# Loading and transposing the norm gain and the shift and scale biases at the start of the kernel

A Trainium2 kernel in Tile, reviewed for correctness before it was run.

## The reference

~~~python
import jax, jax.numpy as jnp
from jax import lax
import numpy as np
D_MODEL = 2048
BATCH = 1
SEQ = 256
DEPTH = 1
N_MIXERS = 2
EXPAND = 2
BRANCH_WIDTH = EXPAND * D_MODEL
SC_WIDTH = 3
LRU_CONV_WIDTH = 4
LRU_HEAD_DIM = 256
LRU_HEADS = BRANCH_WIDTH // LRU_HEAD_DIM
RGLRU_C = 8.0
N_CONV_LAYERS = (DEPTH + 1) // N_MIXERS
N_LRU_LAYERS = DEPTH // N_MIXERS
EPS = 1e-6
kernel_name = "hybrid_shortconv_rglru_adaln"
def rmsnorm(x, g):
    xf = x.astype(jnp.float32)
    y = xf * lax.rsqrt(jnp.mean(xf * xf, axis=-1, keepdims=True) + EPS)
    return (y * g.astype(jnp.float32)).astype(x.dtype)
def adaln(h, c, w, b):
    mod = jnp.einsum('bd,df->bf', jax.nn.silu(c), w) + b
    shift, scale, gate = jnp.split(mod, 3, axis=-1)
    h = h * (1.0 + scale[:, None, :]) + shift[:, None, :]
    return h, gate
def causal_depthwise_conv(u, w):
    width, e = w.shape
    rhs = w[:, None, :].astype(u.dtype)
    return lax.conv_general_dilated(
        u, rhs, window_strides=(1,), padding=[(width - 1, 0)],
        dimension_numbers=('NWC', 'WIO', 'NWC'), feature_group_count=e)
def short_conv_mixer(h, w_in, conv_w, w_out):
    proj = jnp.einsum('bsd,de->bse', h, w_in)
    b_gate, c_gate, v, g = jnp.split(proj, 4, axis=-1)
    u = causal_depthwise_conv(c_gate * v, conv_w)
    y = b_gate * u * jax.nn.silu(g)
    return jnp.einsum('bse,ed->bsd', y, w_out)
def _linear_recurrence_combine(left, right):
    a_l, b_l = left
    a_r, b_r = right
    return a_l * a_r, a_r * b_l + b_r
def rglru_mixer(h, w_in, conv_w, conv_b, w_a, b_a, w_x, b_x, lam, w_out):
    proj = jnp.einsum('bsd,de->bse', h, w_in)
    v, g = jnp.split(proj, 2, axis=-1)
    v = causal_depthwise_conv(v, conv_w) + conv_b
    bsz, seq, e = v.shape
    n_heads, head_dim = w_a.shape[0], w_a.shape[1]
    vh = v.reshape(bsz, seq, n_heads, head_dim)
    r = jax.nn.sigmoid(jnp.einsum('bshi,hij->bshj', vh, w_a) + b_a).reshape(bsz, seq, e)
    i = jax.nn.sigmoid(jnp.einsum('bshi,hij->bshj', vh, w_x) + b_x).reshape(bsz, seq, e)
    log_a = -RGLRU_C * r.astype(jnp.float32) * jax.nn.softplus(-lam.astype(jnp.float32))
    a = jnp.exp(log_a)
    norm_mult = jnp.sqrt(-jnp.expm1(2.0 * log_a))
    b = norm_mult * (i * v).astype(jnp.float32)
    _, hs = lax.associative_scan(_linear_recurrence_combine, (a, b), axis=1)
    y = hs.astype(h.dtype) * jax.nn.silu(g)
    return jnp.einsum('bse,ed->bsd', y, w_out)
def setup_inputs(seed: int = 0) -> dict:
    key = jax.random.key(seed)
    ks = jax.random.split(key, 24)
    D, E, H, Dh = D_MODEL, BRANCH_WIDTH, LRU_HEADS, LRU_HEAD_DIM
    nA, nB = N_CONV_LAYERS, N_LRU_LAYERS
    f32 = jnp.float32
    n = lambda k, shape, s: jax.random.normal(k, shape, f32) * s
    x = jax.random.normal(ks[0], (BATCH, SEQ, D), f32)
    c = jax.random.normal(ks[1], (BATCH, D), f32)
    norm_g = 1.0 + n(ks[2], (DEPTH, D), 0.02)
    ada_w = n(ks[3], (DEPTH, D, 3 * D), 0.5 * D ** -0.5)
    ada_b = n(ks[4], (DEPTH, 3 * D), 0.02)
    sc_w_in = n(ks[5], (nA, D, 4 * E), D ** -0.5)
    sc_conv_w = n(ks[6], (nA, SC_WIDTH, E), SC_WIDTH ** -0.5)
    sc_w_out = n(ks[7], (nA, E, D), E ** -0.5)
    lru_w_in = n(ks[8], (nB, D, 2 * E), D ** -0.5)
    lru_conv_w = n(ks[9], (nB, LRU_CONV_WIDTH, E), LRU_CONV_WIDTH ** -0.5)
    lru_conv_b = n(ks[10], (nB, E), 0.02)
    lru_w_a = n(ks[11], (nB, H, Dh, Dh), Dh ** -0.5)
    lru_b_a = n(ks[12], (nB, H, Dh), 0.02)
    lru_w_x = n(ks[13], (nB, H, Dh, Dh), Dh ** -0.5)
    lru_b_x = n(ks[14], (nB, H, Dh), 0.02)
    a_pow_c = jax.random.uniform(ks[15], (nB, E), f32, minval=0.9, maxval=0.999)
    a0 = a_pow_c ** (1.0 / RGLRU_C)
    lru_lambda = jnp.log(a0) - jnp.log1p(-a0)
    lru_w_out = n(ks[16], (nB, E, D), E ** -0.5)
    final_g = 1.0 + n(ks[17], (D,), 0.02)
    return {
        "x": x, "c": c, "norm_g": norm_g, "ada_w": ada_w, "ada_b": ada_b,
        "sc_w_in": sc_w_in, "sc_conv_w": sc_conv_w, "sc_w_out": sc_w_out,
        "lru_w_in": lru_w_in, "lru_conv_w": lru_conv_w, "lru_conv_b": lru_conv_b,
        "lru_w_a": lru_w_a, "lru_b_a": lru_b_a, "lru_w_x": lru_w_x, "lru_b_x": lru_b_x,
        "lru_lambda": lru_lambda, "lru_w_out": lru_w_out, "final_g": final_g,
    }
def reference(x, c, norm_g, ada_w, ada_b, sc_w_in, sc_conv_w, sc_w_out,
              lru_w_in, lru_conv_w, lru_conv_b, lru_w_a, lru_b_a, lru_w_x, lru_b_x,
              lru_lambda, lru_w_out, final_g):
    for layer in range(DEPTH):
        j = layer // N_MIXERS
        h = rmsnorm(x, norm_g[layer])
        h, gate = adaln(h, c, ada_w[layer], ada_b[layer])
        if layer % N_MIXERS == 0:
            y = short_conv_mixer(h, sc_w_in[j], sc_conv_w[j], sc_w_out[j])
        else:
            y = rglru_mixer(h, lru_w_in[j], lru_conv_w[j], lru_conv_b[j],
                            lru_w_a[j], lru_b_a[j], lru_w_x[j], lru_b_x[j],
                            lru_lambda[j], lru_w_out[j])
        x = x + gate[:, None, :] * y
    return rmsnorm(x, final_g)
_drawn_inputs = setup_inputs
def setup_inputs(seed=0):
    import zlib
    import numpy as np
    out = dict(_drawn_inputs(seed))
    spreads = {}
    factors = {'norm_g': 5.944, 'ada_b': 2.767, 'final_g': 2.829}
    for name, (base, spread) in spreads.items():
        noise = np.random.default_rng([zlib.crc32(name.encode()), seed]).standard_normal(out[name].shape)
        drawn = base * np.exp(spread * noise) if base else spread * noise
        out[name] = __import__('jax').numpy.asarray(drawn.astype(out[name].dtype))
    for name, factor in factors.items():
        out[name] = (out[name] * factor).astype(out[name].dtype)
    return out
~~~

## The kernel before

This version passed the check below.

~~~python
from contextlib import ExitStack, contextmanager
import concourse.bass as bass
import concourse.tile as tile
from concourse import mybir
from concourse._compat import with_exitstack
from concourse.masks import make_identity
F32 = mybir.dt.float32
F32R = mybir.dt.float32r
AF = mybir.ActivationFunctionType
ALU = mybir.AluOpType
P = 128
D = 2048
E = 4096
T = 256
KT = D // P
NCT = E // P
TT = T // P
EPS = 1e-6
CT = 4
NCH = 4
NS = CT * NCH
ADA = [2] * 8
QUARTERS = (1, 2, 3, 0)
SLOT = 2048
ASLOT = 1024
NSLOT = KT // CT + 4 * NCH
LOAD = 0.19
ALOAD = 1.55
PRODUCTS = 0.343
VBLOCK = 0.143
VPIECE = 1.5
VSUM = 1.22
SBLOCK = 0.119
SCOPY = 1.03
SSEED = 2.05
WLAG = 6.0
ALAG = 9.0
WAHEAD = 14.0
AAHEAD = 6.0
RAW0 = 22.9
FIRST = 24.0
ISSUE_US = 2.0
EARLY_US = 2.0
CONV_AT = 44
LOAD_US = 2.65
PIECE_US = 1.47
PRODUCT_US = 0.1133
HI_US = 1.9
LO_US = 2.28
SUM_US = 1.5
STALL_US = 0.4
AHEAD_US = 3.0
ADD_US = 1.22
COPY_US = 1.03
TURN_US = 0.5
PE_TURNS = (2, 4)
TOTAL_US = 2.95
FOLD_US = 0.75
FEATURE_US = 0.5
SHARE = 1.5
PACE = (0, 0, 0, 1, 3, 2, 2, 2, 2, 1)
def plan():
    steps, ready = [], [0.0] * ADA[0]
    done = {}
    pieces = [(sum(ADA[:g]), nk, i) for g, nk in enumerate(ADA) if g for i in range(4 * nk)]
    load, pe, dve, act = 0.0, 4.0, 0.0, 0.0
    burst = SLOT // P
    credit = 0.0
    def ada():
        nonlocal load, dve
        piece = pieces.pop(0)
        load = max(load, dve - AAHEAD) + ALOAD
        dve = max(dve, load + 2.0) + VPIECE
        if piece[2] == 4 * piece[1] - 1:
            ready.extend([dve + ALAG] * piece[1])
        return piece
    def products(n, need):
        nonlocal load, pe, dve, act, credit
        between = []
        load = max(load, pe - WAHEAD)
        pe = max(pe, need, load + min(n, burst) * LOAD + WLAG) + n * PRODUCTS
        for s0 in range(0, n, burst):
            sn = min(burst, n - s0)
            load += sn * LOAD
            act = max(act, load + 2.0) + sn * SBLOCK
            dve = max(dve, load + 2.0) + sn * VBLOCK
            credit += SHARE * sn / burst
            between.append([])
            while pieces and credit >= 1.0:
                credit -= 1.0
                between[-1].append(ada())
        return between
    order = [((ch, ch + 1), q) for ch in range(0, NCH, 2) for q in QUARTERS]
    new = [((0,), QUARTERS[0]), ((1,), QUARTERS[0])] + order[1:]
    while new or any(k < KT for k in done.values()):
        before = []
        hi = sum(r <= pe for r in ready)
        if new:
            p = new.pop(0)
            k0 = done[p] = 0
            if p not in order:
                del done[p]
                done[order[0]] = hi
        else:
            old = [p for p in order if done[p] < KT]
            p = old[0] if hi == KT else min(old, key=lambda p: done[p])
            k0 = done[p]
            while hi == k0:
                while len(ready) == hi:
                    before.append(ada())
                    credit -= 1.0
                pe = max(pe, ready[hi])
                hi = sum(r <= pe for r in ready)
        between = products((hi - k0) * CT * len(p[0]), ready[hi - 1])
        hows = []
        for _ in p[0]:
            seed = k0 > 0 and (act < dve or pieces and hi > 8)
            if k0 == 0:
                act += SCOPY
            elif seed:
                act += SSEED
            else:
                dve += VSUM
            hows.append(seed)
        steps.append((before, *p, k0, hi, hows, between))
        if p in order:
            done[p] = hi
    blocks = [b for step in steps for b in step[-1]][: len(PACE)]
    some = [piece for b in blocks for piece in b]
    for b, n in zip(blocks, PACE):
        b[:], some = some[:n], some[n:]
    blocks[-1].extend(some)
    return steps
@with_exitstack
def short_conv_layer(ctx: ExitStack, tc: tile.TileContext, x, c, norm_g, ada_w, ada_b, w_in, conv_w, w_out, final_g, out):
    nc = tc.nc
    PSUM = bass.MemoryType.PSUM
    line = ctx.enter_context(tc.tile_pool(name="line", bufs=1, side="right"))
    line.tile([P, 56], F32, tag="line", name="line")
    const = ctx.enter_context(tc.tile_pool(name="const", bufs=1))
    const.tile([P, 32], F32, tag="line0", name="line0")
    adap = ctx.enter_context(tc.tile_pool(name="adap", bufs=2))
    wpool = ctx.enter_context(tc.tile_pool(name="wpool", bufs=2))
    drams = ctx.enter_context(tc.tile_pool(name="drams", bufs=2, space=bass.MemoryType.DRAM))
    psum = ctx.enter_context(tc.tile_pool(name="psum", bufs=3, space=PSUM))
    hpool = ctx.enter_context(tc.tile_pool(name="hpool", bufs=1, side="right"))
    line2 = ctx.enter_context(tc.tile_pool(name="line2", bufs=1, side="right"))
    line2.tile([P, 48], F32, tag="line2", name="line2")
    slots = ctx.enter_context(tc.tile_pool(name="slots", bufs=NSLOT, side="right"))
    n_banks = [0]
    def in_turn():
        n_banks[0] += 1
        return f"mm{n_banks[0] % 3}"
    def slot(shape, name, dtype=F32):
        return slots.tile(shape, dtype, tag="slot", name=name)
    def raw_tile(name):
        return wpool.tile([P, SLOT], F32, tag="raw", name=name, bufs=3)
    after = mybir.DependencyInfo(mybir.DependencyClass.NoSync, mybir.DependencyReason.DATA)
    @contextmanager
    def in_order():
        traced = nc.cur_bb.bb.instructions
        n = len(traced)
        yield
        last = {}
        for ins in list(traced[n:]):
            if ins.engine in last:
                tc.add_manual_dep(ins, last[ins.engine], after, reason="in order")
            last[ins.engine] = ins.name
        ended.update(last)
    @contextmanager
    def behind(last, advance=False):
        traced = nc.cur_bb.bb.instructions
        n = len(traced)
        yield
        for ins in list(traced[n:]):
            if ins.engine in last:
                tc.add_manual_dep(ins, last[ins.engine], after, reason="behind")
        if advance:
            last.update((ins.engine, ins.name) for ins in list(traced[n:]) if ins.engine in last)
    @contextmanager
    def later(n):
        now = tc.cur_priority
        tc.cur_priority = now + n
        yield
        tc.cur_priority = now
    def first_load(raw, k):
        col = QUARTERS[0] * E
        nc.sync.dma_start(raw[:, k * CT * P : (k + 1) * CT * P], w_in[0, k * P : (k + 1) * P, col : col + CT * P])
    ended = {}
    pinned = ctx.enter_context(ExitStack())
    pinned.enter_context(in_order())
    rows1 = const.tile([P, P], F32, tag="rows1", name="rows1")
    rows2 = const.tile([96, P], F32, tag="rows2", name="rows2")
    HX = D // 2
    GIVE = 300
    IDLE = (2, 2, 3, 2, 2, 2, 1, 1)
    xt = [[slot([P, HX], f"x{t}{dh}") for dh in range(2)] for t in range(TT)]
    for t in range(TT):
        for dh in range(2):
            nc.sync.dma_start(xt[t][dh], x[t * P : (t + 1) * P, dh * HX : (dh + 1) * HX])
    nc.scalar.dma_start(rows1[64:80, :], c.rearrange("o (k p) -> (o k) p", p=P))
    adas = ada_w[0].rearrange("(k p) (s f) -> p k s f", p=P, s=3)
    NK0 = ADA[0]
    first_ada = []
    for n in range(KT // 4):
        at = wpool.tile([P, SLOT], F32, tag=("lo", "hi")[n % 2], name="at0", bufs=3)
        at = at.rearrange("p (k s f) -> p k s f", k=4, s=2)
        if n == 0:
            wpool.tile([P, 32], F32, tag="line3", name="line3", bufs=1)
        for j, kk in ((0, 2), (2, 2)) if n < 3 else ((0, 2), (2, 1), (3, 1)):
            for s in range(2):
                nc.sync.dma_start(at[:, j : j + kk, s, :], adas[:, 4 * n + j : 4 * n + j + kk, s, 0 : NK0 * P])
        first_ada.extend(at[:, i] for i in range(4))
    raw0 = slot([P, NK0 * CT * P], "raw0")
    for k in range(NK0):
        first_load(raw0, k)
    ident = const.tile([P, P], F32, tag="ident", name="ident")
    make_identity(nc, ident)
    nc.gpsimd.dma_start(rows1[0:16, :], norm_g.rearrange("o (k p) -> (o k) p", p=P))
    nc.gpsimd.dma_start(rows1[16:48, :], ada_b[0:1, 0 : 2 * D].rearrange("o (k p) -> (o k) p", p=P))
    ones_e = const.tile([P, P], F32R, tag="ones", name="ones")
    ones = ones_e.bitcast(F32)
    nc.vector.memset(ones, 1.0)
    eps_t = const.tile([P, 1], F32, tag="eps", name="eps_t")
    nc.vector.memset(eps_t, EPS)
    vec = const.tile([P, 64], F32, tag="vec", name="vec")
    cw = const.tile([P, 96], F32, tag="cw", name="cw")
    silu_c = const.tile([P, KT], F32, tag="silu", name="silu_c")
    def turn(rows, lo, n, dst):
        tp = psum.tile([P, 512], F32, tag="sm", name="tp_v", bufs=2)[:, : n - lo]
        nc.tensor.transpose(tp, rows[lo:n, :], ident[lo:n, lo:n])
        if dst is not None:
            nc.vector.tensor_copy(dst, tp)
        return tp
    turned = [psum.tile([P, CT, T], F32, tag=in_turn(), bufs=1, name="tp_x") for _ in range(3)]
    ones_r = slot([P, 2 * T], "ones_r", F32R)
    nc.vector.memset(ones_r.bitcast(F32), 1.0)
    def idle(n, where):
        for _ in range(IDLE[n]):
            both = ones_r.bitcast(F32) if n < 3 else ones_r
            nc.tensor.matmul(where[:, 0:2, :], both[:, 0:P], both, start=True, stop=True, skip_group_check=True)
    warm = const.tile([P, 1], F32, tag="warm", name="warm")
    silu = nc.scalar.activation(silu_c, turn(rows1, 64, 80, None), AF.Silu)
    root = nc.scalar.activation(warm, eps_t, AF.Sqrt)
    tc.add_manual_dep(root.ins, silu.ins.name, after, reason="one change of table")
    idle(0, turned[2])
    gT = vec[:, 0:16]
    b_shift = vec[:, 16:32]
    b_scale1 = vec[:, 32:48]
    b_both = vec[:, 16:48].rearrange("p (s k) -> p s k", s=2)
    by_block = rows1[:, 0:16]
    side = rows1[0:32, 16:80].rearrange("p (g b) -> p g b", g=4)
    total = rows1[0:32, 16:48]
    total_t = rows1[0:32, 80:112]
    sh_sc = const.tile([P, KT // 2, 2], F32, tag="shsc", name="sh_sc")
    idle(1, turned[2])
    idle(2, turned[2])
    tp_v = turn(rows1, 0, 48, None)
    ssq = const.tile([P, 2, TT], F32, tag="ssq", name="ssq")
    rstd = const.tile([P, TT], F32, tag="rstd", name="rstd")
    junk = hpool.tile([P, TT, HX], F32, tag="big", name="junk")
    for t in range(TT):
        for dh in range(2):
            if t == 0:
                sq = nc.scalar.activation(junk[:, t], xt[t][dh], AF.Square, accum_out=ssq[:, dh, t : t + 1])
                tc.add_manual_dep(sq.ins, root.ins.name, after, reason="one change of table")
            else:
                nc.vector.scalar_tensor_tensor(
                    out=junk[:, t], in0=xt[t][dh], scalar=1.0, in1=xt[t][dh], op0=ALU.mult, op1=ALU.mult,
                    accum_out=ssq[:, dh, t : t + 1],
                )
    nc.vector.tensor_tensor(out=rstd, in0=ssq[:, 0, :], in1=ssq[:, 1, :], op=ALU.add)
    nc.scalar.activation(rstd, rstd, AF.Sqrt, bias=eps_t, scale=1.0 / D)
    nc.vector.reciprocal(rstd, rstd)
    hT = hpool.tile([P, KT, 2 * T], F32R, tag="big", name="hT")
    hh_ = hT[:, :, 0:T]
    hl_ = hT[:, :, T : 2 * T]
    xs = [slot([P, CT, T], f"xs{j}") for j in range(KT // CT)]
    def scaled_x(j):
        c = slice(j % 2 * CT * P, (j % 2 + 1) * CT * P)
        for t in range(TT):
            xp = xt[t][j // 2][:, c]
            nc.scalar.activation(xp, xp, AF.Copy, scale=rstd[:, t : t + 1])
    def turn_x(tp, j):
        for i in range(CT):
            c = slice((j % 2 * CT + i) * P, (j % 2 * CT + i + 1) * P)
            for t in range(TT):
                nc.tensor.transpose(tp[:, i, t * P : (t + 1) * P], xt[t][j // 2][:, c], ident)
    shift = const.tile([P, KT], F32, tag="shift", name="shift")
    scale = const.tile([P, KT], F32, tag="scale", name="scale")
    def features(k, sc, sh, whole):
        hf = xs[k // CT][:, k % CT, :]
        nc.scalar.activation(hh_[:, k], hf, AF.Identity, bias=sh, scale=sc)
        nc.vector.tensor_scalar(out=whole, in0=hf, scalar1=sc, scalar2=sh, op0=ALU.mult, op1=ALU.add)
        nc.vector.tensor_tensor(out=hl_[:, k], in0=whole, in1=hh_[:, k].bitcast(F32), op=ALU.subtract)
    def split(raw, n, lo_tag="lo"):
        hi = wpool.tile([P, SLOT], F32R, tag="hi", name="hi", bufs=3)
        lo = wpool.tile([P, SLOT], F32R, tag=lo_tag, name="lo", bufs=3)
        nc.scalar.copy(hi[:, :n], raw[:, :n])
        last_low[0] = nc.vector.tensor_tensor(
            out=lo[:, :n], in0=raw[:, :n], in1=hi[:, :n].bitcast(F32), op=ALU.subtract
        )
        return hi, lo
    last_low = [None]
    ON_PE = (7, 11, 13, 15)
    sums0 = [psum.tile([P, 2, 2 * P], F32, tag="sm", name="sum0", bufs=2)[:, :, 0:P] for _ in range(NK0)]
    gv0 = adap.tile([P, 2, 2 * P], F32, tag="gv", name="gv0")[:, :, 0 : NK0 * P]
    def sum0(k, f, rows, cols):
        for s in range(2):
            nc.tensor.matmul(
                sums0[f][:, s, :], rows[:, s, f * P : (f + 1) * P], cols,
                start=k == ON_PE[0] and s == 0, stop=k is None, skip_group_check=True,
            )
    def sum_of(n, f):
        k = ON_PE[n]
        sum0(k, f, first_ada[k], silu_c[:, k : k + 1].to_broadcast([P, P]))
    def sum0_of(n):
        for f in range(NK0):
            sum_of(n, f)
    for k in range(KT):
        c_k = silu_c[:, k : k + 1]
        if k == 0:
            nc.vector.tensor_scalar_mul(gv0, first_ada[k], c_k)
        elif k not in ON_PE:
            nc.vector.scalar_tensor_tensor(out=gv0, in0=first_ada[k], scalar=c_k, in1=gv0, op0=ALU.mult, op1=ALU.add)
    scaled_x(0)
    scaled_x(1)
    nc.scalar.copy(vec[:, 0:48], tp_v)
    turn_x(turned[0], 0)
    nc.scalar.copy(xs[0], turned[0])
    scaled_x(2)
    nc.vector.tensor_scalar_add(b_scale1, b_scale1, 1.0)
    turn_x(turned[1], 1)
    idle(3, turned[2])
    sum0_of(0)
    scaled_x(3)
    nc.scalar.copy(xs[1], turned[1])
    turn_x(turned[2], 2)
    nc.scalar.copy(xs[2], turned[2])
    turned.append(psum.tile([P, CT, T], F32, tag=in_turn(), bufs=1, name="tp_x"))
    idle(4, turned[3])
    turn_x(turned[3], 3)
    nc.scalar.copy(xs[3], turned[3])
    for k in range(NK0):
        nc.scalar.activation(xs[0][:, k, :], xs[0][:, k, :], AF.Copy, scale=gT[:, k : k + 1])
    tp_idle = psum.tile([P, CT, T], F32, tag=in_turn(), bufs=1, name="tp_idle")
    sum0_of(1)
    idle(5, tp_idle)
    sum0_of(2)
    idle(6, tp_idle)
    for f in range(NK0):
        sum_of(3, f)
        sum0(None, f, gv0, ones)
    idle(7, tp_idle)
    hi0 = wpool.tile([P, SLOT], F32R, tag="hi", name="hi", bufs=3)
    lo0 = wpool.tile([P, SLOT], F32R, tag="lo", name="lo", bufs=3)
    w = CT * P
    def first_sums(k):
        nc.vector.tensor_tensor(out=sh_sc[:, k], in0=sums0[k][:, :, 0], in1=b_both[:, :, k], op=ALU.add)
    def first_parts(k):
        c = slice(k * w, (k + 1) * w)
        nc.scalar.copy(hi0[:, c], raw0[:, c])
        nc.vector.tensor_tensor(out=lo0[:, c], in0=raw0[:, c], in1=hi0[:, c].bitcast(F32), op=ALU.subtract)
    first_sums(0)
    first_parts(0)
    first_sums(1)
    features(0, sh_sc[:, 0, 1:2], sh_sc[:, 0, 0:1], gv0[:, 0])
    first_parts(1)
    features(1, sh_sc[:, 1, 1:2], sh_sc[:, 1, 0:1], gv0[:, 1])
    def taps(ct, u, cv):
        for i in range(2):
            nc.vector.scalar_tensor_tensor(
                out=u[:, 1 + i : T], in0=cv[:, 0 : T - 1 - i], scalar=cw[:, 32 - 32 * i + ct : 33 - 32 * i + ct],
                in1=u[:, 1 + i : T], op0=ALU.mult, op1=ALU.add,
            )
    def conv(ct, u, cv):
        nc.scalar.activation(u, cv, AF.Copy, scale=cw[:, 64 + ct : 65 + ct])
        taps(ct, u, cv)
    def split_y(dst, y):
        nc.scalar.copy(dst[:, :, 0, :], y)
        nc.vector.tensor_tensor(out=dst[:, :, 1, :], in0=y, in1=dst[:, :, 0, :].bitcast(F32), op=ALU.subtract)
    acc = {}
    sums = {}
    def ada_load(k0, nk, piece):
        w = nk * P
        kk = ASLOT // (2 * w)
        j = piece * kk
        at = adap.tile([P, ASLOT], F32, tag="at", name="at", bufs=4)
        at4 = at.rearrange("p (k s f) -> p k s f", k=kk, s=2)
        for s in range(2):
            nc.sync.dma_start(at4[:, :, s, :], adas[:, j : j + kk, s, k0 * P : k0 * P + w])
        return at4
    def ada_sums(k0, nk, piece, at4):
        if piece == 0:
            sums[k0] = adap.tile([P, 2, 2 * P], F32, tag="gv", name="gv")
        gv = sums[k0][:, :, 0 : nk * P]
        kk = ASLOT // (2 * nk * P)
        for i in range(kk):
            k = piece * kk + i
            c_k = silu_c[:, k : k + 1]
            if k == 0:
                nc.vector.tensor_scalar_mul(gv, at4[:, i], c_k)
            else:
                nc.vector.scalar_tensor_tensor(out=gv, in0=at4[:, i], scalar=c_k, in1=gv, op0=ALU.mult, op1=ALU.add)
    def block_sums(gv):
        tp = psum.tile([P, 512], F32, tag="sm", name="tp_g", bufs=2)
        nc.vector.transpose(tp, gv)
        nc.vector.reduce_sum(by_block, tp.rearrange("p (b j) -> p b j", j=32), axis=mybir.AxisListType.X)
        for g in range(4):
            nc.vector.tensor_copy(out=side[:, g, :], in_=by_block[32 * g : 32 * g + 32, :])
    def ada_turn(k0, nk):
        tp = psum.tile([P, 4, P], F32, tag="sm", name="tp_g", bufs=2)
        gv = sums[k0][:, :, 0 : nk * P]
        for o in range(2 * nk):
            nc.tensor.transpose(tp[:, o, :], gv[:, o // nk, (o % nk) * P : (o % nk + 1) * P], ident)
        return tp
    def ada_total(k0, nk, tp):
        if tp is not None:
            gs = const.tile([P, 2, nk], F32, tag="gs", name="gs", bufs=2)
            nc.vector.reduce_sum(gs.rearrange("p s k -> p (s k)"), tp, axis=mybir.AxisListType.X)
            return gs[:, 0], gs[:, 1]
        block_sums(sums[k0].rearrange("p s f -> p (s f)"))
        gs = const.tile([P, 2, nk], F32, tag="gs", name="gs", bufs=2)
        for g in range(4):
            nc.vector.reduce_sum(
                gs[32 * g : 32 * g + 32], side.rearrange("p g (s k b) -> p b s k g", s=2, k=nk)[:, g], axis=mybir.AxisListType.X
            )
        return gs[:, 0], gs[:, 1]
    opener = [None]
    def product(dst, hi, lo, k, i, begins, left, ends):
        w, h = ((hi, hh_), (hi, hl_), (lo, hh_))[i]
        mm = last_mm[0] = nc.tensor.matmul(dst, w, h[:, k], start=begins and left, stop=ends, skip_group_check=True)
        if begins and left:
            opener[0] = mm
        elif begins:
            tc.add_manual_dep(mm.ins, opener[0].ins.name, after, reason="the bank's flags are cleared first")
    def chunk_products(bank, hi, lo, o0, k, k0, k1, seed=False, late=False):
        begins = k == k0 and not seed
        terms = [(m, i) for i in (0, 2, 1) for m in range(CT)] if late else [(m, i) for m in range(CT) for i in range(3)]
        for m, i in terms:
            o = slice(o0 + m * P, o0 + (m + 1) * P)
            product(bank[:, m, :], hi[:, o], lo[:, o], k, i, begins and i == 0, m % 2 == 0, k == k1 - 1 and (m, i) == terms[-1])
    last_mm = [None]
    def opening_products(bank, hi, lo, w, o0, s0, sk, k1):
        terms = [(i, m, t) for ts in ((0, 1), (2,)) for i in range(sk) for m in range(CT) for t in ts]
        for i, m, t in terms:
            o = slice(i * w + o0 + m * P, i * w + o0 + (m + 1) * P)
            k = s0 + i
            product(
                bank[:, m, :], hi[:, o], lo[:, o], k, t, k == 0 and t == 0, m % 2 == 0,
                k == k1 - 1 and (i, m, t) == terms[-1],
            )
    def keep(ch, q, k0, bank, seed=False):
        if k0 == 0 or seed:
            if k0 == 0:
                acc[ch, q] = slot([P, CT, T], f"acc{ch}{q}")
            nc.scalar.copy(acc[ch, q], bank)
        else:
            nc.vector.tensor_tensor(out=acc[ch, q], in0=bank, in1=acc[ch, q], op=ALU.add)
    flat = []
    for n, (before, chs, q, k0, k1, seeds, between) in enumerate(plan()):
        assert not before
        w = len(chs) * CT * P
        for s0, some in zip(range(k0, k1, SLOT // w), between):
            flat.append((n, chs, q, k0, k1, seeds, w, s0, min(SLOT // w, k1 - s0), some))
    N = len(flat)
    todo = [item for b, block in enumerate(flat) for item in [("w", b)] + [("a", p) for p in block[-1]]][1:]
    raws, parted = {}, {0: (hi0, lo0)}
    waiting, turning, totals, whole_sums, scaled = [], [], [], [], []
    banks = {}
    clock = dict(dma=RAW0, pe=FIRST, dve=RAW0 - ISSUE_US, act=FIRST)
    ready = [NK0]
    ys = []
    mixing = []
    whole = [0] * NCH
    def spend(engine, us, since=0.0):
        clock[engine] = max(clock[engine], since) + us
        return clock[engine]
    last_load = [None]
    def issue():
        while todo:
            free = [i for i, (kind, item) in enumerate(todo) if not held(kind, item)]
            if not free or free[0] and todo[free[0]][0] == "a":
                return
            kind, item = todo.pop(free[0])
            if kind == "w":
                _, chs, q, _, _, _, w, s0, sk, _ = flat[item]
                n = sk * w
                col = q * E + chs[0] * CT * P
                raws[item] = raw_tile("raw_s")
                last_load[0] = nc.sync.dma_start(
                    raws[item][:, :n].rearrange("p (k f) -> p k f", k=sk),
                    w_in[0, s0 * P : (s0 + sk) * P, col : col + w].rearrange("(k p) f -> p k f", p=P),
                )
                raws[item, "at"] = spend("dma", LOAD_US * n / SLOT, clock["dve"] + ISSUE_US)
            else:
                at4 = ada_load(*item)
                waiting.append((item, at4, spend("dma", PIECE_US, clock["dve"] + ISSUE_US)))
    def held(kind, item):
        return item > 3 and item - 3 not in parted if kind == "w" else len(waiting) == 4
    def halves(b, n):
        return [slice(0, n // 2), slice(n // 2, n)] if b == 2 else [slice(0, n)]
    def high(b):
        _, _, _, _, _, _, w, _, sk, _ = flat[b]
        n = sk * w
        while b not in raws:
            sum_one()
        hi = wpool.tile([P, SLOT], F32R, tag="hi", name="hi", bufs=3)
        for h in halves(b, n):
            nc.scalar.copy(hi[:, h], raws[b][:, h])
        spend("act", HI_US * n / SLOT, raws.pop((b, "at")))
        return hi, n, clock["act"]
    def low(b, hi, n, at):
        lo = wpool.tile([P, SLOT], F32R, tag="lo", name="lo", bufs=3)
        raw = raws.pop(b)
        for h in halves(b, n):
            nc.vector.tensor_tensor(out=lo[:, h], in0=raw[:, h], in1=hi[:, h].bitcast(F32), op=ALU.subtract)
        parted[b] = hi, lo
        spend("dve", LO_US * n / SLOT, at)
        issue()
    def sum_one():
        (k0, nk, piece), at4, at = waiting.pop(0)
        ada_sums(k0, nk, piece, at4)
        spend("dve", SUM_US, at)
        if piece == 4 * nk - 1:
            turning.append((k0, nk, clock["dve"]))
        issue()
    def sum_some(end, stall):
        while waiting and waiting[0][2] <= clock["dve"] + stall and max(clock["dve"], waiting[0][2]) + SUM_US <= end:
            sum_one()
    def turn_sums(by):
        while turning and turning[0][0] in PE_TURNS and turning[0][2] <= by:
            k0, nk, _ = turning.pop(0)
            totals.append((k0, nk, ada_turn(k0, nk), clock["pe"]))
    def total_sums():
        while totals:
            k0, nk, tp, at = totals.pop(0)
            while waiting and max(clock["dve"], waiting[0][2]) + SUM_US <= at + STALL_US:
                sum_one()
            whole_sums.append((k0, nk, ada_total(k0, nk, tp)))
            spend("dve", FOLD_US, at)
        while turning and turning[0][0] not in PE_TURNS:
            k0, nk, _ = turning.pop(0)
            whole_sums.append((k0, nk, ada_total(k0, nk, None)))
            spend("dve", TOTAL_US)
    def all_scales():
        while whole_sums:
            k0, nk, (sums_shift, sums_scale) = whole_sums.pop(0)
            ks = slice(k0, k0 + nk)
            nc.vector.tensor_tensor(out=scale[:, ks], in0=sums_scale, in1=b_scale1[:, ks], op=ALU.add)
            nc.vector.tensor_tensor(out=scale[:, ks], in0=scale[:, ks], in1=gT[:, ks], op=ALU.mult)
            nc.vector.tensor_tensor(out=shift[:, ks], in0=sums_shift, in1=b_shift[:, ks], op=ALU.add)
            spend("dve", STALL_US)
            scaled.append((k0, nk))
    def all_features():
        while scaled:
            k0, nk = scaled.pop(0)
            for k in range(k0, k0 + nk):
                features(k, scale[:, k : k + 1], shift[:, k : k + 1], sums[k0][:, k - k0])
            ready[0] = k0 + nk
            spend("act", nk * FEATURE_US)
            spend("dve", 2 * nk * FEATURE_US)
    def get_ready(k):
        while ready[0] < k:
            while not turning and not totals and not whole_sums and not scaled:
                issue()
                sum_one()
            turn_sums(clock["dve"])
            total_sums()
            all_scales()
            all_features()
    passes = {block[0]: block for block in flat}
    def open_bank(n, j):
        _, chs, q, _, _, seeds, _, _, _, _ = passes[n]
        banks[n, j] = psum.tile([P, CT, T], F32, tag=in_turn(), bufs=1, name="mm_s")
        if seeds[j]:
            nc.scalar.copy(banks[n, j], acc[chs[j], q])
            spend("act", COPY_US)
    def close_bank(n, j):
        _, chs, q, k0, k1, seeds, _, _, _, _ = passes[n]
        ch = chs[j]
        keep(ch, q, k0, banks[n, j], seeds[j])
        spend(*(("act", COPY_US) if k0 == 0 or seeds[j] else ("dve", ADD_US)), clock["pe"])
        whole[ch] += k1 == KT
        if k1 == KT and whole[ch] == 4:
            for h in range(0, CT, 2):
                mixing.extend(mixed(ch, h))
    def mixed(ch, h):
        cq, vq, gq, bq = (acc[ch, q][:, h : h + 2, :] for q in QUARTERS)
        cts = [(j, ch * CT + h + j) for j in range(2)]
        def taken():
            nc.vector.tensor_tensor(out=cq, in0=cq, in1=vq, op=ALU.mult)
            nc.scalar.activation(gq, gq, AF.Silu)
            for j, ct in cts:
                nc.scalar.activation(vq[:, j, :], cq[:, j, :], AF.Copy, scale=cw[:, 64 + ct : 65 + ct])
        def turned():
            for j, ct in cts:
                taps(ct, vq[:, j, :], cq[:, j, :])
            nc.vector.tensor_tensor(out=gq, in0=gq, in1=bq, op=ALU.mult)
            nc.vector.tensor_tensor(out=vq, in0=vq, in1=gq, op=ALU.mult)
            ys.append(slot([P, 2, 2, T], f"y{len(ys)}", F32R))
            nc.scalar.copy(ys[-1][:, :, 0, :], vq)
        def low():
            nc.vector.tensor_tensor(out=ys[-1][:, :, 1, :], in0=vq, in1=ys[-1][:, :, 0, :].bitcast(F32), op=ALU.subtract)
        return [(SUM_US / 2, taken), (2 * SUM_US, turned), (SUM_US / 2, low)]
    def mix_some(end):
        while mixing and clock["dve"] + mixing[0][0] <= end:
            us, do = mixing.pop(0)
            do()
            spend("dve", us)
    issue()
    clock["dve"] = FIRST
    low(1, *high(1))
    open_bank(0, 0)
    ended_pass = None
    for b, (n, chs, q, k0, k1, seeds, w, s0, sk, _) in enumerate(flat):
        us = sk * len(chs) * CT * 3 * PRODUCT_US
        begin, end = clock["pe"], clock["pe"] + us
        last = s0 + sk == k1
        for e in ("dve", "act"):
            clock[e] = max(clock[e], begin)
        early = b + 2 < N and raws.get((b + 2, "at"), begin) > begin - EARLY_US
        for closing in (early, not early):
            if closing:
                if ended_pass is not None:
                    close_bank(ended_pass, len(passes[ended_pass][1]) - 1)
                    ended_pass = None
            else:
                far = b + 2 < N and raws.get((b + 2, "at"), begin) > begin + us / len(chs)
                nxt = b + 2 < N and not far and high(b + 2)
        get_ready(s0 + sk)
        if nxt:
            sum_some(nxt[2] + STALL_US, HI_US)
            if not turning or turning[0][0] not in PE_TURNS:
                low(b + 2, *nxt)
                nxt = None
        if last and n + 1 in passes:
            open_bank(n + 1, 0)
            if len(chs) == 1 and len(passes[n + 1][1]) == 2:
                open_bank(n + 1, 1)
        adds = last and len(chs) == 2 and k0 > 0 and not seeds[0]
        sum_some(begin + us / len(chs), STALL_US)
        total_sums()
        hi, lo = parted.pop(b)
        parted[b] = None
        for j in range(len(chs)):
            bank = banks[n, j]
            if b == 0:
                for k in range(NK0):
                    chunk_products(bank, hi, lo, k * w, k, k0, k1, late=True)
            elif k0 == 0 and b + j < 4:
                opening_products(bank, hi, lo, w, j * CT * P, s0, sk, k1)
            else:
                for i in range(sk):
                    chunk_products(bank, hi, lo, i * w + j * CT * P, s0 + i, k0, k1, seeds[j])
            if j == 0:
                clock["pe"] = begin + us / len(chs)
                turn_sums(clock["pe"] - TURN_US)
                if last and len(chs) == 2:
                    close_bank(n, 0)
                    if n + 1 in passes:
                        open_bank(n + 1, 1)
                total_sums()
                all_scales()
                all_features()
                if far:
                    nxt = high(b + 2)
                    sum_some(nxt[2] + STALL_US, HI_US)
                if nxt:
                    low(b + 2, *nxt)
                sum_some(end + AHEAD_US, STALL_US)
                mix_some(end + AHEAD_US)
        clock["pe"] = end
        if last:
            ended_pass = n
        if ready[0] == KT:
            pinned.close()
        if b == CONV_AT:
            load = nc.sync.dma_start(rows2[:, :], conv_w.rearrange("w (k p) -> (w k) p", p=P))
            tc.add_manual_dep(load.ins, last_load[0].ins.name, after, reason="behind this piece's load")
            turn(rows2, 0, 96, cw)
    close_bank(ended_pass, len(passes[ended_pass][1]) - 1)
    for us, do in mixing:
        do()
    ys.extend(slot([P, 2, 2, T], f"y{j}", F32R) for j in range(len(ys), NCT // 2))
    gates = [slot([P, 2, 512], f"gate{j}") for j in range(2)]
    zs = [slot([P, 2, 2, T], f"z{j}") for j in range(2)]
    for j in range(2):
        nc.sync.dma_start(
            gates[j].rearrange("p a f -> p (a f)"),
            ada_b[0:1, 2 * D + j * 1024 : 2 * D + (j + 1) * 1024].partition_broadcast(P),
        )
    def gate(dc):
        return gates[dc // 2][:, dc % 2, :]
    gate_todo = [(dc, j) for dc in range(4) for j in range(0, KT, 2)]
    gate_held, gate_whole = [], []
    gacc = [None]
    def gate_piece():
        if not gate_todo:
            return
        dc, j = gate_todo.pop(0)
        at = adap.tile([P, ASLOT], F32, tag="at", name="at_g", bufs=4)
        at3 = at.rearrange("p (k f) -> p k f", k=2)
        load = nc.sync.dma_start(at3, adas[:, j : j + 2, 2, dc * 512 : (dc + 1) * 512])
        tc.add_manual_dep(load.ins, last_load[0].ins.name, after, reason="behind this piece's load")
        gate_held.append((dc, j, at3))
    def gate_sums(add=False):
        if not (gate_whole if add else gate_held):
            return
        traced = nc.cur_bb.bb.instructions
        n = len(traced)
        with later(GIVE):
            if add:
                gate_add()
            else:
                gate_summed(*gate_held.pop(0))
        for ins in list(traced[n:]):
            if ins.engine == last_low[0].ins.engine:
                tc.add_manual_dep(ins, last_low[0].ins.name, after, reason="behind the low part of the next piece")
    def gate_summed(dc, j, at3):
        if j == 0:
            gacc[0] = adap.tile([P, 512], F32, tag="gv", name="gacc")
        ga = gacc[0]
        for i in range(2):
            s = silu_c[:, j + i : j + i + 1]
            if j + i == 0:
                nc.vector.tensor_scalar_mul(ga, at3[:, i, :], s)
            else:
                nc.vector.scalar_tensor_tensor(out=ga, in0=at3[:, i, :], scalar=s, in1=ga, op0=ALU.mult, op1=ALU.add)
        if j + 2 == KT:
            block_sums(ga)
            nc.vector.reduce_sum(total_t[:, 0:16], side.rearrange("p g b -> p b g"), axis=mybir.AxisListType.X)
            nc.vector.transpose(total, total_t)
            row = drams.tile([512], F32, tag="row", name="row")
            nc.gpsimd.dma_start(row.rearrange("(b i) -> b i", b=16), total[0:16, :])
            whole = adap.tile([P, 512], F32, tag="gv", name="gate_w")
            nc.gpsimd.dma_start(whole, row.partition_broadcast(P))
            gate_whole.append((dc, whole, n_piece))
    def gate_add():
        dc, whole, _ = gate_whole.pop(0)
        nc.vector.tensor_tensor(out=gate(dc), in0=whole, in1=gate(dc), op=ALU.add)
    KP = 8
    n_piece = 0
    for ct in range(NS, NCT, 2):
        for q in QUARTERS:
            bank = psum.tile([P, CT, T], F32, tag=in_turn(), bufs=1, name="mm_b")[:, 0:2]
            col = q * E + ct * P
            for kp in range(0, KT, KP):
                raw = raw_tile("raw")
                last_load[0] = nc.sync.dma_start(
                    raw.rearrange("p (k f) -> p k f", k=KP),
                    w_in[0, kp * P : (kp + KP) * P, col : col + 2 * P].rearrange("(k p) f -> p k f", p=P),
                )
                hi, lo = split(raw, SLOT)
                for m in range(2):
                    for i in range(KP):
                        k = kp + i
                        o = slice((i * 2 + m) * P, (i * 2 + m + 1) * P)
                        for j in range(3):
                            product(bank[:, m, :], hi[:, o], lo[:, o], k, j, k == 0 and j == 0, m == 0, k == KT - 1 and j == 2)
                n_piece += 1
                if n_piece % 2:
                    if gate_whole and n_piece >= gate_whole[0][2] + 3:
                        gate_sums(add=True)
                    gate_piece()
                else:
                    gate_sums()
            z = zs[q // 2][:, q % 2]
            if q == 1:
                nc.scalar.copy(z, bank)
                zc = z
            elif q == 2:
                nc.vector.tensor_tensor(out=zc, in0=bank, in1=zc, op=ALU.mult)
                for j in range(2):
                    conv(ct + j, z[:, j, :], zc[:, j, :])
                u = z
            elif q == 3:
                nc.scalar.activation(z, bank, AF.Silu)
                nc.vector.tensor_tensor(out=u, in0=u, in1=z, op=ALU.mult)
            else:
                nc.vector.tensor_tensor(out=u, in0=bank, in1=u, op=ALU.mult)
                split_y(ys[ct // 2], u)
    assert not gate_todo and not gate_held
    big = hpool.tile([P, 4, D], F32, tag="big", name="big")
    fg = big[:, 2, :]
    for t in range(TT):
        nc.sync.dma_start(big[:, t, :], x[t * P : (t + 1) * P, :])
    nc.sync.dma_start(fg, final_g.rearrange("(o d) -> o d", o=1).partition_broadcast(P))
    fsq = const.tile([P, TT, 4], F32, tag="fsq", name="fsq")
    EP = 4
    LATE = 3
    def out_mm(po, t, ep, hi, lo):
        for i in range(EP):
            ct = ep * EP + i
            y = ys[ct // 2][:, ct % 2]
            yh = y[:, 0, t * P : (t + 1) * P]
            yl = y[:, 1, t * P : (t + 1) * P]
            o = slice(i * 512, (i + 1) * 512)
            opens = ct == 0 and dc < 3
            nc.tensor.matmul(po, yh, hi[:, o], start=opens, stop=False, skip_group_check=True)
            nc.tensor.matmul(po, yh, lo[:, o], start=False, stop=False, skip_group_check=True)
            nc.tensor.matmul(po, yl, hi[:, o], start=False, stop=ct == NCT - 1, skip_group_check=True)
    part_sum = const.tile([P, TT], F32, tag="part_sum", name="part_sum")
    def finish(t):
        fs = const.tile([P, 1], F32, tag="fs", name="fs", bufs=2)
        r = big[:, t]
        pr = big[:, 3, 1024 + t * 512 : 1536 + t * 512]
        nc.scalar.activation(pr, po[t], AF.Square, scale=D**-0.5, accum_out=fsq[:, t, 3:4])
        nc.scalar.activation(fs, fsq[:, t, 3:4], AF.Sqrt, bias=part_sum[:, t : t + 1])
        nc.vector.reciprocal(fs, fs)
        nc.scalar.activation(r[:, 512:1024], r[:, 512:1024], AF.Copy, scale=fs)
        nc.vector.tensor_scalar_mul(r[:, 0:512], r[:, 0:512], fs)
        nc.sync.dma_start(out[t * P : (t + 1) * P, 0:1024], r[:, 0:1024])
        nc.scalar.activation(r[:, 1024:1536], r[:, 1024:1536], AF.Copy, scale=fs)
        nc.vector.scalar_tensor_tensor(
            out=r[:, 1536:D], in0=po[t], scalar=fs, in1=fg[:, 1536:D], op0=ALU.mult, op1=ALU.mult
        )
        nc.sync.dma_start(out[t * P : (t + 1) * P, 1024:D], r[:, 1024:D])
    for dc in range(4):
        dcs = slice(dc * 512, (dc + 1) * 512)
        both = [psum.tile([P, TT, 512], F32, tag=in_turn(), bufs=1, name="mm_o") for _ in range(1 + (dc == 3))]
        po = [both[-t][:, t] for t in range(TT)]
        n_ep = NCT // EP
        late = []
        if dc == 3:
            for t in range(TT):
                nc.scalar.copy(po[t], big[:, t, dcs])
        for ep in range(n_ep):
            first = dc == 0 and ep == 0
            raw = wpool.tile([P, SLOT], F32, tag="raw" if first else "lo", name="raw_o", bufs=3)
            nc.sync.dma_start(
                raw.rearrange("p (k f) -> p k f", k=EP),
                w_out[0, ep * EP * P : (ep + 1) * EP * P, dcs].rearrange("(k p) f -> p k f", p=P),
            )
            if dc == 3:
                raw3 = raw.rearrange("p (k f) -> p k f", k=EP)
                nc.vector.tensor_tensor(
                    out=raw3, in0=raw3, in1=gate(dc).unsqueeze(1).to_broadcast([P, EP, 512]), op=ALU.mult
                )
            hi, lo = split(raw, SLOT, "raw")
            if dc == 0 and ep == 1:
                gate_sums(add=True)
            out_mm(po[0], 0, ep, hi, lo)
            if dc == 3 and ep >= n_ep - LATE:
                late.append((ep, hi, lo))
            else:
                out_mm(po[1], 1, ep, hi, lo)
        def gated(t, bank, c0, n):
            cs = slice(dc * 512 + c0, dc * 512 + c0 + n)
            r = big[:, t, cs]
            p0 = (dc % 2) * 1024 + t * 512 + c0
            pr = big[:, 3, p0 : p0 + n]
            nc.vector.tensor_tensor(out=pr, in0=bank, in1=gate(dc)[:, c0 : c0 + n], op=ALU.mult)
            nc.vector.tensor_tensor(out=r, in0=r, in1=pr, op=ALU.add)
            nc.scalar.activation(pr, r, AF.Square, scale=D**-0.5, accum_out=fsq[:, t, dc : dc + 1])
            nc.vector.tensor_tensor(out=r, in0=r, in1=fg[:, cs], op=ALU.mult)
            if dc == 2:
                ps = part_sum[:, t : t + 1]
                nc.vector.reduce_sum(ps, fsq[:, t, 0:3], axis=mybir.AxisListType.X)
                nc.vector.tensor_scalar_add(ps, ps, EPS)
        if dc == 3:
            finish(0)
        else:
            gated(0, po[0], 0, 512)
        for ep, hi, lo in late:
            out_mm(po[1], 1, ep, hi, lo)
        if dc == 3:
            finish(1)
        else:
            gated(1, po[1], 0, 512)
_INS = ["x", "c", "norm_g", "ada_w", "ada_b", "sc_w_in", "sc_conv_w", "sc_w_out", "final_g"]
def kernel(**inputs):
    import numpy as _np
    import concourse.bacc as _bacc
    from concourse.bass_utils import run_bass_kernel_spmd as _run
    nc = _bacc.Bacc("TRN2", target_bir_lowering=False, num_devices=1)
    arrays, args = {}, []
    for name in _INS:
        a = _np.ascontiguousarray(inputs[name])
        if name in ("x", "sc_conv_w"):
            a = a.reshape(a.shape[1:])
        arrays[f"in_{name}_dram"] = a
        args.append(nc.dram_tensor(f"in_{name}_dram", a.shape, mybir.dt.from_np(a.dtype), kind="ExternalInput").ap())
    args.append(nc.dram_tensor("out_0_dram", (T, D), F32, kind="ExternalOutput").ap())
    with tile.TileContext(nc, schedule_with_timeline_sim=True) as tc:
        short_conv_layer(tc, *args)
    r = _run(nc, [arrays], core_ids=[0])
    return r.results[0]["out_0_dram"].reshape(1, T, D)
~~~

## The change

The gain `norm_g` and the first two thirds of `ada_b` are now loaded as 12 rows of 512 floats into a tile called `wide`, in place of 48 rows of 128 floats in `rows1`. This gives the two GpSimd DMAs fewer and longer runs. Four PE transposes of [12, 128] put the values in one PSUM bank, and a permuted copy into `vec` restores the feature-block order. Rows 0 to 31 of `rows1` are no longer filled by a load, so the scratch square `total_t` is cleared once.

~~~diff
--- before.py
+++ after.py
@@ -215,10 +215,11 @@
     for k in range(NK0):
         first_load(raw0, k)
     ident = const.tile([P, P], F32, tag="ident", name="ident")
     make_identity(nc, ident)
-    nc.gpsimd.dma_start(rows1[0:16, :], norm_g.rearrange("o (k p) -> (o k) p", p=P))
-    nc.gpsimd.dma_start(rows1[16:48, :], ada_b[0:1, 0 : 2 * D].rearrange("o (k p) -> (o k) p", p=P))
+    wide = slot([P, 4 * P], "wide")
+    nc.gpsimd.dma_start(wide[0:4, :], norm_g.rearrange("o (r f) -> (o r) f", f=4 * P))
+    nc.gpsimd.dma_start(wide[4:12, :], ada_b[0:1, 0 : 2 * D].rearrange("o (r f) -> (o r) f", f=4 * P))
     ones_e = const.tile([P, P], F32R, tag="ones", name="ones")
     ones = ones_e.bitcast(F32)
     nc.vector.memset(ones, 1.0)
     eps_t = const.tile([P, 1], F32, tag="eps", name="eps_t")
@@ -251,12 +252,15 @@
     by_block = rows1[:, 0:16]
     side = rows1[0:32, 16:80].rearrange("p (g b) -> p g b", g=4)
     total = rows1[0:32, 16:48]
     total_t = rows1[0:32, 80:112]
+    nc.vector.memset(total_t, 0.0)
     sh_sc = const.tile([P, KT // 2, 2], F32, tag="shsc", name="sh_sc")
     idle(1, turned[2])
     idle(2, turned[2])
-    tp_v = turn(rows1, 0, 48, None)
+    tp_v = psum.tile([P, 512], F32, tag="sm", name="tp_v", bufs=2)[:, 0:48].rearrange("p (j q) -> p j q", j=4)
+    for j in range(4):
+        nc.tensor.transpose(tp_v[:, j], wide[0:12, j * P : (j + 1) * P], ident[0:12, 0:12])
     ssq = const.tile([P, 2, TT], F32, tag="ssq", name="ssq")
     rstd = const.tile([P, TT], F32, tag="rstd", name="rstd")
     junk = hpool.tile([P, TT, HX], F32, tag="big", name="junk")
     for t in range(TT):
@@ -324,9 +328,9 @@
         elif k not in ON_PE:
             nc.vector.scalar_tensor_tensor(out=gv0, in0=first_ada[k], scalar=c_k, in1=gv0, op0=ALU.mult, op1=ALU.add)
     scaled_x(0)
     scaled_x(1)
-    nc.scalar.copy(vec[:, 0:48], tp_v)
+    nc.scalar.copy(vec[:, 0:48].rearrange("p (q j) -> p j q", j=4), tp_v)
     turn_x(turned[0], 0)
     nc.scalar.copy(xs[0], turned[0])
     scaled_x(2)
     nc.vector.tensor_scalar_add(b_scale1, b_scale1, 1.0)
~~~

## The check

The check is the build for the chip, then a run in the instruction-level simulator with its race detector on. The run must end, and the outputs must be finite and agree with the reference within bounds. The ways it can end:

A. it passes
B. a data race: two accesses to the same memory (SBUF, PSUM or DRAM) that nothing orders, a PSUM bank conflict among them
C. a semaphore race: a wait that different increments can meet, or an increment or clear that is not ordered with a wait and can change what the wait sees
D. deadlock or hang: instructions wait on each other for ever, whether the build finds the cycle, the simulator stops, or the run times out
E. NaN or inf turns up in an output or on the way
F. wrong values: finite, but they differ from the reference by more than the check allows
G. a read of memory that was never written or still holds another tile's data, or an access out of bounds
H. the build refuses the kernel: no space, an operand or instruction that the hardware rules do not allow, or a check of the builder such as low-precision accumulation
I. the chip stops the program with an error

## The review, before the run

**Layout of `vec`.** `wide[0:4]` holds `norm_g` with f = 512, so row r, column j*128+p is feature (4r+j)*128+p. `wide[4:12]` holds `ada_b[0:4096]` in the same form. Transpose j writes `tp_v[p, j, q] = wide[q, j*128+p]`. The copy goes to `vec[:, 0:48].rearrange("p (q j) -> p j q", j=4)`, which is column 4q+j.
- Gain block k is at q = k//4, j = k%4, so it lands in column k.
- Shift block k is at q = 4+k//4, so it lands in column 16+k.
- The scale blocks begin at q = 8, so they land in columns 32 to 47.

These match `gT`, `b_shift` and `b_scale1`. Both sides of the copy are [128, 4, 12].

**Never-written bytes in `rows1`.** This place deserves the least trust. The old loads filled partitions 0–47 across all 128 columns, and later code relied on that. `nc.vector.transpose(total, total_t)` reads a full 32x32 square, while `reduce_sum(total_t[:, 0:16], ...)` writes only half of it. The other half, `rows1[0:32, 96:112]`, used to hold gain and bias values.
- `nc.vector.memset(total_t, 0.0)` covers `rows1[0:32, 80:112]`, the whole square, and nothing writes columns 96–111 afterwards.
- `by_block` is columns 0–15. It is written on all 128 partitions by `reduce_sum` before it is copied.
- `side` is columns 16–79 on partitions 0–31. It is filled by four 16-column copies before each read.
- `total` is written whole by the transpose, and only `total[0:16, :]` leaves by DMA.
- The rows of `c` are on partitions 64–79, which the memset does not touch. They are transposed long before `by_block` reuses them.

No other reader of the old contents remains.

**`wide` itself.** Only 12 partitions are written and only `wide[0:12, ...]` is read, over all 512 columns. The reads start at partition 0 and match `ident[0:12, 0:12]`. Tile orders the two GpSimd DMAs before the transposes.

**Slots.** NSLOT is 4+16 = 20. The tiles of the tag are first written in this order: four `x`, `raw0`, `wide`, `ones_r`, four `xs`, then 16 `acc`. Eleven slots are taken before the first `acc`, against ten before the change. Nine `acc` fit at once; the other seven need the four `x`, `raw0`, `wide` and `ones_r`, which is exactly seven. All seven have their last use in the opening. `wide` ends with its four transposes, and `ones_r` ends with `idle(7, tp_idle)`. The steady state is still 4 `xs` plus 16 `acc`, and the `ys` take over the `xs` as before. No new tag or larger tile adds space.

**Order and cycles.** Inside `in_order`, Pool runs `make_identity` and then the two loads. Vector runs its memsets and does not wait for PE before `ones_r`. If the extra memset on `rows1` is ordered against the load and transpose of `c`, those need only `ident` and a DMA. `idle` needs `ones_r`, which precedes the memset on Vector. No loop of waits forms.

**PSUM.** `tp_v` still takes one bank of tag `sm` (bufs=2), after the transpose of `c` and before the two `sums0`. Its reader, the copy into `vec`, still precedes `sum0_of(0)` in code. The four transposes write disjoint 12-column ranges. They overwrite and do not accumulate, so cleared flags in the bank are harmless, as the Trainium skill's PSUM page says of transposes packed in a bank. All 48 columns on 128 partitions are written before the copy reads them.

**Races.** Every new access is through a Tile tile. `tensor_scalar_add(b_scale1, ...)` follows the strided `vec` write with a true overlap. The memset, the reduce and the 32x32 transpose are all on Vector and tracked on one tile.

**Numerics.** An fp32 transpose passes values through, so `vec` holds the same numbers. The cleared half of `total_t` lands in rows 16–31 of `total`, which are not read.

Chances: A 93%, B 1%, C 0.5%, D 1.5%, E 0.5%, F 1%, G 1.5%, H 1%, I 0%.
Forecast: A

## The result

The version passed the check. It also gave the right result on a Trainium2 chip.

## An earlier try

An earlier version of this change read memory that it had not written, or went out of bounds:

~~~text
RuntimeError: Attempt to read data for sbuf tensor rows1_84 (id: 6) accessed memory that's partially uninitialized
~~~

From that version to this one:

~~~diff
--- before.py
+++ after.py
@@ -253,6 +253,7 @@
     side = rows1[0:32, 16:80].rearrange("p (g b) -> p g b", g=4)
     total = rows1[0:32, 16:48]
     total_t = rows1[0:32, 80:112]
+    nc.vector.memset(total_t, 0.0)
     sh_sc = const.tile([P, KT // 2, 2], F32, tag="shsc", name="sh_sc")
     idle(1, turned[2])
     idle(2, turned[2])
~~~

## Which parts matter

Each of these was run through the same check:

- the change without its part at lines 255 to 255 (from `sh_sc = const.tile([P, KT // 2, 2], F32, tag="shsc", name="sh_sc")`) of the kernel before: read memory that it had not written, or went out of bounds ("RuntimeError: Attempt to read data for sbuf tensor rows1_84 (id: 6) accessed memory that's partially uninitialized")
- the change without its part at lines 258 to 258 (from `tp_v = turn(rows1, 0, 48, None)`) of the kernel before: produced NaN or inf ("NonfiniteError: tp_v_155 has 5120 nan elements, 83.33333333333334%")

## Why

**The scratch square in `rows1`.** This is the riskiest place. Before the change, the loads into `rows1[0:16, :]` and `rows1[16:48, :]` filled partitions 0 to 47 over all 128 columns. Much later `gate_summed` uses `total_t = rows1[0:32, 80:112]` as scratch. `nc.vector.reduce_sum(total_t[:, 0:16], ...)` writes only columns 80 to 95, while `nc.vector.transpose(total, total_t)` reads columns 80 to 111. Columns 96 to 111 were therefore covered only by the old loads, which the change moves to `wide`.

The line `nc.vector.memset(total_t, 0.0)` replaces that cover. The earlier try lacked only this line, and the run without that part repeats it. Both stop with "accessed memory that's partially uninitialized" on `rows1_84`. The message names the tensor and not the instruction. The transpose is the read that fits, because half of its input is written.

The zeros do not alter the result. Input columns 16 to 31 of the square become rows 16 to 31 of `total`, and the DMA sends only `total[0:16, :]`. The other scratch views are covered by their own writers. `by_block` is written on all partitions by `reduce_sum`, and `side` by four 16-column copies.

**The transposes into `tp_v`.** `tp_v = turn(rows1, 0, 48, None)` had to go along with the loads. The run that keeps it reports "tp_v_155 has 5120 nan elements, 83.33333333333334%". The tile has 128 * 48 = 6144 elements, and 6144 - 5120 = 1024 = 32 * 32. That is the size of the square which the memset fills, and it is the only part of `rows1[0:48, :]` written by then.

In the passing version the four transposes read `wide[0:12, j * P : (j + 1) * P]`. For j from 0 to 3 this covers the 12 rows and 512 columns that the two DMAs write. Tile orders the DMAs before the transposes through the tile `wide`.

**The order of the columns in `vec`.** Transpose j puts row q of `wide` in `tp_v[:, j, q]`, which holds feature block 4q + j. The copy goes to `vec[:, 0:48].rearrange("p (q j) -> p j q", j=4)`, column 4q + j. Gain blocks land in columns 0 to 15, shift biases in 16 to 31, and scale biases in 32 to 47. These are the views `gT`, `b_shift` and `b_scale1`.

A plain copy into column 12j + q would put block 4 in column 1. That would give finite wrong values without any memory fault (not run).

**The slots.** `wide` takes one more slot under the tag `slot`, which has NSLOT = 4 + 16 = 20. Four `x`, `raw0`, `wide`, `ones_r` and four `xs` make 11 before the first `acc`. Nine `acc` find a free slot. The other seven can take over those of the four `x`, `raw0`, `wide` and `ones_r`, whose last uses all come earlier in the code. A `wide` kept alive through the main loop would have left no slot for the last `acc` until one of the `xs` was released (not run).

**The PSUM bank.** The four transposes write disjoint ranges of 12 columns in one bank of tag `sm`. Nothing accumulates there while `tp_v` holds the bank, and the copy into `vec` reads the 48 columns only after all four.

**What the evidence does not settle.** The runs with a part left out test the memset and the transposes only. The permuted copy and the slot count rest on reading the code, together with the passing runs in the simulator and on the chip. Whether the wider loads save time is not shown.

## On a chip

The version gave the right result on a Trainium2 chip, so the values are confirmed for that run. A simulator pass alone leaves the chip's timing open, and the chip run shown reports a right result but no timing; this rests on the results shown and on no skill page.

## The review in hindsight

The forecast was right. The step that decided it was following the old contents of `rows1` to every later reader: "`nc.vector.transpose(total, total_t)` reads a full 32x32 square, while `reduce_sum(total_t[:, 0:16], ...)` writes only half of it." The earlier try and the run without the memset fail on that tile, so the place given the least trust was the right one. The index work on `vec` and the slot count agree with the passing run.

One step has no line behind it: "Pool runs `make_identity` and then the two loads." The body of `make_identity` is not in the kernel, so the engines it uses were assumed. The conclusion did not hang on it, since nothing in the change makes the identity wait for the loads.

## What to carry to other kernels

When a load is moved to another tile, list every later view of the old tile, including scratch views that reuse its bytes under another name. For each, compare what is written with what is read: a 32x32 transpose reads its whole input even when only half of the output is wanted. Where the uncovered bytes do not reach the result, replace the lost cover with an explicit write over them, ahead of the first read and clear of data still in use. When rows are regrouped for a wider load, work out the column of every block in each group, because a wrong permutation can give finite wrong values and no memory fault.
